# A change to a kernel

A Trainium2 kernel in raw Bass. Each change is traced through the code before it is run; then its result is given, and at the end why.

## The inputs

From the reference program:

~~~python
D_MODEL = 1024
BATCH = 1
SEQ = 512
DEPTH = 1
DEC_BATCH = 8
DEC_SEQ = 1
PAST_LEN = 4096
PAGE_SIZE = 128
D_MIX = D_MODEL
D_POOL = D_MIX // 4
D_CONV = D_MIX // 4
D_LRU = D_MIX // 2
D_IN = D_POOL + 2 * D_CONV + 2 * D_LRU
SPLITS = (D_POOL, D_POOL + D_CONV, D_POOL + 2 * D_CONV, D_POOL + 2 * D_CONV + D_LRU)
POOL_WINDOWS = (2, 4, 8, 16)
N_POOL_GROUPS = len(POOL_WINDOWS)
POOL_GROUP = D_POOL // N_POOL_GROUPS
POOL_BUF = max(POOL_WINDOWS) - 1
CONV_WIDTH = 31
CONV_BUF = CONV_WIDTH - 1
LRU_CONV_WIDTH = 4
LRU_BUF = LRU_CONV_WIDTH - 1
LRU_HEADS = 8
LRU_HEAD_DIM = D_LRU // LRU_HEADS
LRU_C = 8.0
N_EXPERTS = 32
TOP_K = 4
D_FF = D_MODEL
SWIGLU_ALPHA = 1.702
SWIGLU_LIMIT = 7.0
MOE_BLOCK = 128
RMS_EPS = 1e-6
LN_EPS = 1e-5
kernel_name = "hybrid_pool_conformer_rglru_moe_decoder_step"
~~~

The reference program's inputs, by name, type and shape:

~~~text
x_prompt: float32 [1, 512, 1024]
x_sample: float32 [8, 1, 1024]
state_pool: float32 [1, 8, 15, 256]
state_conv: float32 [1, 8, 30, 256]
state_lru_conv: float32 [1, 8, 3, 512]
state_lru_h: float32 [1, 8, 512]
c_prompt: float32 [1, 1024]
c_sample: float32 [8, 1024]
ada_w: float32 [1, 1024, 6144]
ada_b: float32 [1, 6144]
norm1_g: float32 [1, 1024]
w_in: float32 [1, 1024, 1792]
pool_w: float32 [1, 4, 64, 64]
pool_scale: float32 [1, 256]
conv_dw: float32 [1, 31, 256]
conv_b: float32 [1, 256]
conv_ln_g: float32 [1, 256]
conv_ln_b: float32 [1, 256]
lru_conv_w: float32 [1, 4, 512]
lru_conv_b: float32 [1, 512]
lru_wa: float32 [1, 8, 64, 64]
lru_ba: float32 [1, 512]
lru_wx: float32 [1, 8, 64, 64]
lru_bx: float32 [1, 512]
lru_lambda: float32 [1, 512]
w_out: float32 [1, 1024, 1024]
norm2_g: float32 [1, 1024]
router_w: float32 [1, 1024, 32]
router_b: float32 [1, 32]
moe_w_gate: float32 [1, 32, 1024, 1024]
moe_b_gate: float32 [1, 32, 1024]
moe_w_up: float32 [1, 32, 1024, 1024]
moe_b_up: float32 [1, 32, 1024]
moe_w_down: float32 [1, 32, 1024, 1024]
moe_b_down: float32 [1, 32, 1024]
final_g: float32 [1024]
~~~

## The kernel

This version passes the check below. Parts that the changes do not touch are left out, as marked.

~~~python
from contextlib import ExitStack
import concourse.bass as bass
from concourse import mybir
F32 = mybir.dt.float32
F32R = mybir.dt.float32r
I32 = mybir.dt.int32
U32 = mybir.dt.uint32
ALU = mybir.AluOpType
ACT = mybir.ActivationFunctionType
AX = mybir.AxisListType
P = 128
D = 1024
KC = D // P
SEQ, NB = 512, 8
TOK = SEQ + NB
TT = SEQ // P + 1
ROWS = [P] * (TT - 1) + [NB]
NC = NB + 1
D_POOL, D_CONV, D_LRU = 256, 256, 512
D_IN = D_POOL + 2 * D_CONV + 2 * D_LRU
PB, CB, LB = 15, 30, 3
CW, LW = 31, 4
E, K, DFF = 32, 4, 1024
K_PE = 2
XTRA = 16
TASKS = E + XTRA
CH = 2048
R_LO, R_HI = 8, 4
ADA_A = 8
WIN = D_IN // 256
ADA_B = 16
WOUT = 4
C_WIN, C_ADAB, C_WOUT = ADA_A, ADA_A + WIN, ADA_A + WIN + ADA_B
C_MOE = C_WOUT + WOUT
PER = 12
FIRST = 8
HI2 = 6
LO_POOL = (1, 4, 7, 10)
N_AT = 60
GLU_MAX = 6.99995324
USED0, LO0 = 16, 8
PRM_LOADS, BC_LOADS = 22, 9
WOUT_AT = {5: (0,), 6: (1, 2), 7: (3,)}
WIN_ORDER = [1, 2, 3, 4, 0, 5, 6]
RMS_EPS, LN_EPS = 1e-6, 1e-5
def trunk_program(nc, x_prompt, x_sample, state_pool, state_conv, state_lru_conv, state_lru_h, c_prompt, c_sample,
# ... lines 47 to 51 left out
    top = nc.sbuf_usable_end
    def place(start, *items):
        out, at = [], base + start
        for name, shape, dt in items:
            out.append(nc.alloc_sbuf_tensor_at(name, shape, dt, offset=at))
            n = 4
            for s in shape[1:]:
                n *= s
            at += -(-n // 32) * 32
        assert at <= top, (name, at, top)
        return out, at - base
    (w_lo, w_hi), X0 = place(0, ("w_lo", [P, R_LO, CH], F32R), ("w_hi", [P, R_HI, CH], F32R))
    (raw,), _ = place(0, ("raw", [P, R_LO, CH], F32))
    (ident, tri, ones, iota1, pmod, prmT, etab, bsel, cols, task_i, cT, tokv, wts, wfull, adab), XC = place(
        X0, ("ident", [P, P], F32), ("tri", [P, P], F32), ("ones", [P, P], F32), ("iota1", [P, P], F32),
        ("pmod", [P, P], F32), ("prmT", [P, 112], F32), ("etab", [P, TASKS + 2], F32), ("bsel", [12, 12, NC], F32),
        ("cols", [P, 64], F32), ("task_i", [1, 64], I32), ("cT", [P, KC, NC], F32), ("tokv", [P, TT, K], F32),
        ("wts", [P, TT, K], F32), ("wfull", [P, TT, E], F32), ("adab", [12, 512], F32))
    A0 = XC
    (hT_hi, hT_lo), W0 = place(A0, ("hT_hi", [P, KC, TOK], F32R), ("hT_lo", [P, KC, TOK], F32R))
    (oT, oS), OEND = place(A0, ("oT", [P, TT - 1, 2, KC, P], F32R), ("oS", [P, 2, KC, NB], F32R))
    assert OEND <= W0
    (bias_raw, scr1), _ = place(A0, ("bias_raw", [2 * E, 2 * DFF], F32), ("scr1", [P, D], F32))
    (W,), Z0 = place(W0, ("W", [P, 10, TOK], F32))
    (x1,), _ = place(W0, ("x1", [P, TT, D], F32))
    PW = PB + SEQ
    (tail,), _ = place(W0, ("tail", [38, 3 * 512], F32))
    (modA, cv, lr, ng, c_all, st_pool, st_conv, st_lru, st_h, hf, mT, hs), Z1 = place(
        Z0, ("modA", [NC, 2048], F32), ("cv", [35, D_CONV], F32), ("lr", [8, D_LRU], F32), ("ng", [1, D], F32),
        ("c_all", [NC, D], F32), ("st_pool", [NB * PB, D_POOL], F32),
        ("st_conv", [NB * PB, 2, D_CONV], F32), ("st_lru", [NB * LB, D_LRU], F32), ("st_h", [NB, D_LRU], F32),
        ("hf", [P, 2, TOK], F32), ("mT", [P, 2 * KC, NC], F32), ("hs", [P, KC, NB], F32))
    (u_pool, a_conv, v_conv, sg_conv, x_lru, g_lru), B0 = place(
        Z0, ("u_pool", [P, 2, PB + TOK], F32), ("a_conv", [P, 2, CB + TOK], F32), ("v_conv", [P, 2, TOK], F32),
        ("sg_conv", [P, 2, TOK], F32), ("x_lru", [P, 4, LB + TOK], F32), ("g_lru", [P, 4, TOK], F32))
    (bd_pool, bd_a, bd_x, modst, sT_conv, sT_pool, sT_lru, sT_h, h_tail, rc16,
# ... lines 88 to 94 left out
    (btab,), _ = place(B2, ("btab", [P, 2 * DFF], F32R))
# ... lines 96 to 116 left out
    (raw2,), _ = place(N0 + 4096, ("raw2", [P, 4, CH], F32))
# ... lines 118 to 127 left out
    mod_d = nc.dram_tensor("mod_scratch", (NC, 4 * D), F32).ap()
    x2_d = nc.dram_tensor("x2_scratch", (TT * P, D), F32).ap()
    h2_d = nc.dram_tensor("h2_scratch", (TOK, D), F32).ap()
    y_d = nc.dram_tensor("y_scratch", (TOK * K, D), F32).ap()
    ctx = ExitStack()
    with ctx:
        psum = ctx.enter_context(nc.psum_tensor("psum", [P, 8, 512], F32))
        bk = [psum[:, i, :] for i in range(8)]
        def pair(i):
            return psum[:, i:i + 2, 0:TOK // 2]
        def two(ap):
            return ap.rearrange("p (h n) -> p h n", h=2)
        def sem(name):
            return ctx.enter_context(nc.semaphore(name))
        raw_full = [sem(f"raw_full{i}") for i in range(R_LO)]
        hi_done, lo_done, chunk_used = sem("hi_done"), sem("lo_done"), sem("chunk_used")
# ... lines 144 to 160 left out
        pool_in, pool_ps, oT_done = sem("pool_in"), sem("pool_ps"), sem("oT_done")
# ... lines 162 to 164 left out
        x2_loaded, wo_ps, x2_done, x2_spill = sem("x2_loaded"), sem("wo_ps"), sem("x2_done"), sem("x2_spill")
        sd2_done, h2_ready, h2_spill, h2T_ps, h2T_done, logit_ps = (
            sem("sd2_done"), sem("h2_ready"), [sem("h2_spill0"), sem("h2_spill1")], sem("h2T_ps"), sem("h2T_done"), sem("logit_ps"))
        exp_in, exp_done, o_split, mu_ps, pp_done, slots_done, idx_ps, tables_done = (
            sem("exp_in"), sem("exp_done"), sem("o_split"), sem("mu_ps"), sem("pp_done"), sem("slots_done"),
            sem("idx_ps"), sem("tables_done"))
# ... lines 171 to 181 left out
        def cvp(row, m):
            return prmT[:, 35 * m + row:35 * m + row + 1]
        def lrp(row, m):
            return prmT[:, 70 + 8 * m + row:70 + 8 * m + row + 1]
        WO_BANK = (6, 4)
        N1G = 102
        EPS, LNEPS, SSQ, RSTD, SP8, SAVE, SSQ2, SD2, WCOL = 0, 1, 2, 8, 14, 30, 32, 44, 50
        def halves(ap):
            return ap.rearrange("p (k n) -> p k n", k=4)
        def wide(ap):
            return ap.rearrange("p (k n) -> p k n", k=KC)
        def z_wait(eng, z):
            if z % 2:
                eng.wait_ge(chunk_used, C_WIN + z // 2 + 1)
            else:
                eng.wait_ge(z_ps, z // 2 + 1)
        def split_no(c):
            return c - ADA_A if c < C_ADAB else c - ADA_A - ADA_B
        def hi_slot(c):
            return w_hi[:, split_no(c) % R_HI, :]
        def at(s, c):
            if isinstance(s, int):
                if c < 0:
                    return at(s - 1, c + PER)
                return USED0 + (c + 1 if s == 0 else PER * s - (PER - FIRST) + c + 1)
            return s * PER + (USED0 + c + 1 - (PER - FIRST))
        def last_at(n, c):
            return n * PER + (USED0 + c + 1 - PER)
        def lo_at(s, c):
            by_pool = sum(j <= c for j in LO_POOL)
            first = sum(j < FIRST for j in LO_POOL)
            if c in LO_POOL:
                return m_lop, by_pool if isinstance(s, int) and s == 0 else \
                    s * len(LO_POOL) + (first - len(LO_POOL) + by_pool)
            of = PER - len(LO_POOL)
            return m_lo, LO0 + c + 1 - by_pool if isinstance(s, int) and s == 0 else \
                s * of + (LO0 + FIRST - first - of + c + 1 - by_pool)
        def last_lo_at(n, c):
            sem_, count = lo_at(n, c)
            early = sum(j < FIRST for j in LO_POOL)
            return sem_, count - (early if c in LO_POOL else FIRST - early)
        def m_raw(c):
            return raw[:, c, :] if c < R_LO else raw2[:, c - R_LO, :]
        def m_wlo(c):
            return w_lo[:, c, :] if c < R_LO else w_lo2[:, c - R_LO, :]
        def m_whi(c):
            return w_hi[:, c % HI2, :] if c % HI2 < R_HI else w_hi2[:, c % HI2 - R_HI, :]
        def full(s, c):
            return s * 16 + 16 if c < FIRST else s * 16
        def tasks(eng, cycle):
            cycle(0)
            cycle(1)
            with eng.Fori(2, E) as s:
                cycle(s)
            eng.wait_ge(tables_done, 1)
            n = eng.value_load(task_i[0:1, N_AT:N_AT + 1], min_val=E, max_val=TASKS)
            with eng.Fori(E, TASKS) as s:
                with eng.If(s < n):
                    cycle(s)
            return n
        def wo_wait(eng, t):
            if t == TT - 1:
                eng.wait_ge(chunk_used, C_WOUT + WOUT)
            else:
                eng.wait_ge(wo_ps, t + 1)
        def o_parts(hl, kk):
            return oT[:, :, hl, kk, :], oS[:, hl, kk, :]
        def by_tile(ap):
            return ap[:, 0:SEQ].rearrange("p (t c) -> p t c", c=P), ap[:, SEQ:TOK]
        block = ctx.enter_context(nc.Block())
        @block.sync
        def _(sp):
            sp.dma_start(c_all[0:NB, :], c_sample).then_inc(c_loaded, 16)
            sp.dma_start(c_all[NB:NC, :], c_prompt).then_inc(c_loaded, 16)
            sp.dma_start(adab[:, :], ada_b[0].rearrange("(n c) -> n c", c=512)).then_inc(adab_loaded, 16)
            loads = [0]
            def load_p(dst, src):
                sp.dma_start(dst, src).then_inc(prm_loaded, 16)
                loads[0] += 1
            def small_loads():
                load_p(cv[0:CW, :], conv_dw[0])
                load_p(cv[31:32, :], conv_b)
# ... lines 264 to 283 left out
                assert loads[0] == PRM_LOADS
            def load(c, src):
                slot = c % R_LO
                if c >= R_LO:
                    sp.wait_ge(chunk_used, c - R_LO + 1)
                sp.dma_start(raw[:, slot, :].rearrange("p (k n) -> p k n", k=src.shape[1]), src)\
                    .then_inc(raw_full[slot], 16)
            ada = ada_w[0].rearrange("(k p) n -> p k n", p=P)
            win = w_in[0].rearrange("(k p) n -> p k n", p=P)
# ... lines 293 to 311 left out
            def rows_of(mat, e, j):
                if isinstance(e, int):
                    m = mat[0, e].rearrange("(k p) n -> p k n", p=P)
                else:
                    m = mat[0, bass.ds(e, 1)].rearrange("o (k p) n -> p (o k) n", p=P)
                return m[:, 2 * j:2 * j + 2, :]
            def m_load(c, src):
                sp.dma_start(m_raw(c).rearrange("p (k n) -> p k n", k=2), src).then_inc(m_full[c], 16)
            def gate_up(s, e):
                for c in range(FIRST):
                    if isinstance(s, int) and s == 0:
                        sp.wait_ge(chunk_used, C_MOE)
                    else:
                        sp.wait_ge(m_used, at(s, c - PER))
                    m_load(c, rows_of((moe_w_gate, moe_w_up)[c // 4], e, c % 4))
            def down(s, e):
                for c in range(FIRST, PER):
                    if isinstance(s, int) and s == 1:
                        sp.wait_ge(tables_done, 1)
                    else:
                        sp.wait_ge(m_used, at(s, c - PER))
                    m_load(c, rows_of(moe_w_down, e, c % 4))
# ... lines 334 to 375 left out
        def _(g):
            n_chain = [0]
            def link(ins):
                n_chain[0] += 1
                ins.then_inc(pool_chain, 1)
                g.wait_ge(pool_chain, n_chain[0])
            g.memset(bd_pool[:, :, :], 0.0)
# ... lines 383 to 420 left out
            A, B = v_conv, sg_conv
# ... lines 422 to 425 left out
            link(tt(A[:, :, 0:SEQ], u_pool[:, :, PB:PB + SEQ], u_pool[:, :, PB - 1:PB + SEQ - 1], ALU.add))
            def double(dst, src, q, m, w):
                link(g.tensor_copy(dst[q, m, 0:w], src[q, m, 0:w]))
                link(tt(dst[q, m, w:SEQ], src[q, m, w:SEQ], src[q, m, 0:SEQ - w], ALU.add))
# ... lines 430 to 432 left out
            double(A, B, all_, 1, 4)
            double(B, A, low_, 1, 8)
            for q, m, s in ((top_, 0, A), (low_, 0, B), (top_, 1, A), (low_, 1, B)):
                inv = cols[q, WCOL + m:WCOL + m + 1]
                link(tt(head[q, :], s[q, m, 0:16], rc16[q, m, :], ALU.mult))
                link(g.tensor_scalar(A[q, m, 0:SEQ], s[q, m, 0:SEQ], inv, None, ALU.mult))
                link(g.tensor_copy(A[q, m, 0:16], head[q, :]))
                link(g.tensor_scalar(A[q, m, SEQ:TOK], win_s[q, m, :], inv, None, ALU.mult))
                link(tt(A[q, m, :], A[q, m, :], u_pool[q, m, PB:PB + TOK], ALU.subtract))
            g.memset(head[:, :], 0.0).then_inc(pool_d_done, 1)
            def lru_out(m):
                j = m % 2
                g.wait_ge(mix_done, m + 2)
                g.wait_ge(z_ev, m + 9)
                link(tt(W[:, 4 + j, :], W[:, 2 + j, :], g_lru[:, m, :], ALU.mult))
                for o, w in zip(o_parts(0, 4 + m), by_tile(W[:, 4 + j, :])):
                    link(g.tensor_copy(o, w))
                for lo_, hi_, w in zip(o_parts(1, 4 + m), o_parts(0, 4 + m), by_tile(W[:, 4 + j, :])):
                    ins = tt(lo_, w, hi_.bitcast(F32), ALU.subtract)
                ins.then_inc(oT_done, 1)
            z_wait(g, 13)
            lru_out(0)
            lru_out(1)
            lru_out(2)
            lru_out(3)
            g.wait_ge(mod_out, 128)
            g.wait_ge(tail_ps, 1)
            g.wait_ge(o_split, 4)
            g.wait_ge(oT_done, 4)
            g.dma_start(x2[:, 0:TT - 1, :], x_prompt[0].rearrange("(t p) d -> p t d", p=P)).then_inc(x2_loaded, 16)
            g.dma_start(x2[0:NB, TT - 1, :], x_sample.rearrange("b s d -> (b s) d")).then_inc(x2_loaded, 16)
            for dst, src in ((g1b, 0), (sh2b, 1), (A2b, 2)):
                g.dma_start(dst[:, :], mod_d[NB:NC, src * D:(src + 1) * D].to_broadcast([P, D])).then_inc(bc_loaded, 16)
            for dst, src in ((g1s, 0), (sh2s, 1), (A2s, 2)):
                g.dma_start(dst[:, :], mod_d[0:NB, src * D:(src + 1) * D]).then_inc(bc_loaded, 16)
            g.dma_start(h2f[:, 0, :], norm2_g.to_broadcast([P, D])).then_inc(bc_loaded, 16)
            g.dma_start(rw[:, :, :], router_w[0].rearrange("(k p) e -> p k e", p=P)).then_inc(bc_loaded, 16)
            g.dma_start(rbb[:, :], router_b.to_broadcast([P, E])).then_inc(bc_loaded, 16)
            for t in range(TT):
                g.wait_ge(x2_done, 2 * t + 2)
                g.dma_start(x2_d[t * P:t * P + ROWS[t], :], x2[0:ROWS[t], t, :]).then_inc(x2_spill, 16)
            g.wait_ge(x2_spill, 16 * TT)
            g.wait_ge(h2_ready, TT)
            link(g.memset(xrow[:, :], 0.0))
            def lo(s, c, last=False):
                g.wait_ge(m_hi, last_at(s, c) if last else at(s, c))
                tt(m_wlo(c), m_raw(c), m_whi(c).bitcast(F32), ALU.subtract).then_inc(m_lop, 1)
            h2_last, y_last = g.to_reg(TOK - 1), g.to_reg(TOK * K - 1)
            def gather(i, count):
                at_ = slice(i, i + 1) if isinstance(i, int) else bass.ds(i, 1)
                g.tensor_copy(gcur[:, :], gidx[:, at_]).then_inc(cur_done, 1)
                g.wait_ge(cur_done, count)
                g.sem_inc(cur_set, 1)
                g.indirect_dma_start(
                    out=xrow[:, :], out_offset=None, in_=h2_d,
                    in_offset=bass.IndirectOffsetOnAxis(ap=gcur[:, 0:1], axis=0),
                    bounds_check=h2_last, oob_is_err=False).then_inc(x_rows, 16)
            def scatter(i, count):
                at_ = slice(i, i + 1) if isinstance(i, int) else bass.ds(i, 1)
                g.tensor_copy(scur[:, :], sidx[:, at_]).then_inc(cur_done, 1)
                g.wait_ge(cur_done, count)
                g.sem_inc(cur_set, 1)
                g.indirect_dma_start(
                    out=y_d, out_offset=bass.IndirectOffsetOnAxis(ap=scur[:, 0:1], axis=0), in_=yst[:, :],
                    in_offset=None, bounds_check=y_last, oob_is_err=False).then_inc(y_out, 16)
# ... lines 498 to 526 left out
        def _(act):
            ac = nc.scalar
            n_chain = [0]
            def link(ins):
                n_chain[0] += 1
                ins.then_inc(act_chain, 1)
                act.wait_ge(act_chain, n_chain[0])
            def hi(c):
                slot, use = c % R_LO, c // R_LO
                act.wait_ge(raw_full[slot], 16 * (use + 1))
                if split_no(c) >= R_HI:
                    before = c - R_HI if c < C_WOUT else c - R_HI - ADA_B
                    act.wait_ge(chunk_used, before + 1)
                ac.activation(hi_slot(c), raw[:, slot, :], ACT.Copy).then_inc(hi_done, 1)
            act.wait_ge(c_loaded, 32)
            ac.activation(modA[0:NC, 0:D], c_all[:, :], ACT.Sigmoid).then_inc(silu_done, 1)
            def small_parameters():
                act.wait_ge(prm_ps, 1)
                link(ac.activation(prmT[:, 0:110], bk[6][:, 0:110], ACT.Copy))
                act.wait_ge(st_ps, 1)
                ac.activation(sT_pool[:, :, :].rearrange("p a b -> p (a b)"), bk[5][:, 0:240], ACT.Copy)
                ac.activation(sT_lru[:, :, :].rearrange("p a b -> p (a b)"), bk[5][:, 240:336], ACT.Copy)
                ac.activation(sT_h[:, :, :].rearrange("p a b -> p (a b)"), bk[5][:, 336:368], ACT.Copy)
                link(ac.activation(sT_conv[:, :, :].rearrange("p a b -> p (a b)"), bk[7][:, 0:480], ACT.Copy))
                link(ac.activation(cols[:, SP8:SP8 + 4], prmT[:, 77:78 + 24:8], ACT.Abs))
                ac.activation(cols[:, SP8 + 4:SP8 + 8], cols[:, SP8:SP8 + 4], ACT.Exp, scale=-1.0).then_inc(prm_done, 1)
            def squares():
                act.wait_ge(x_loaded, 32)
                act.wait_ge(consts_done, 1)
                for t in range(TT):
                    link(ac.activation(scr1[0:ROWS[t], :], x1[0:ROWS[t], t, :], ACT.Square,
                                       accum_out=cols[0:ROWS[t], SSQ + t:SSQ + t + 1]))
                ac.activation(cols[:, RSTD:RSTD + TT], cols[:, SSQ:SSQ + TT], ACT.Sqrt, scale=1.0 / D,
                              bias=cols[:, EPS:EPS + 1]).then_inc(ss1_done, 1)
            for n in range(4):
                act.wait_ge(chunk_used, 2 * n + 2)
                if n == 0:
                    act.wait_ge(cT_done, 1)
# ... lines 565 to 580 left out
            def z_tile():
                z_wait(act, zi[0])
                zi[0] += 1
                return pair(2 * ((zi[0] - 1) % 2))
            def gates(m):
                j = m % 2
                act.wait_ge(gates_ps, m + 1)
                link(ac.activation(two(W[:, 2 + j, :]), pair(4), ACT.Sigmoid, bias=lrp(5, m)))
                ac.activation(two(W[:, 4 + j, :]), pair(6), ACT.Sigmoid, bias=lrp(6, m)).then_inc(gates_done, 1)
                ac.activation(W[:, 2 + j, :], W[:, 2 + j, :], ACT.Tanh, scale=cols[:, SP8 + m:SP8 + m + 1])\
                    .then_inc(lru_act, 1)
            def roots(m):
                act.wait_ge(lru_dve, m + 1)
                ac.activation(W[:, 2 + m % 2, :], W[:, 2 + m % 2, :], ACT.Sqrt, scale=4.0).then_inc(lru_sqrt, 1)
            for i in range(WIN):
                if i + 3 < WIN:
                    hi(C_WIN + i + 3)
                for j in range(2):
# ... lines 599 to 603 left out
                    if tile_ >= 10:
                        act.wait_ge(prm_done, 1)
                        ac.activation(two(g_lru[:, tile_ - 10, :]), src, ACT.Gelu_apprx_tanh).then_inc(z_ev, 1)
                    elif tile_ >= 6:
                        dst = x_lru[:, tile_ - 6, LB:LB + TOK]
                        ac.activation(two(dst), src, ACT.Copy).then_inc(z_ev, 1)
                    elif tile_ >= 4:
                        ac.activation(two(sg_conv[:, tile_ - 4, :]), src, ACT.Sigmoid).then_inc(z_ev, 1)
                    else:
                        ac.activation(two(v_conv[:, tile_ - 2, :]), src, ACT.Copy).then_inc(z_ev, 1)
                if i == 3:
                    gates(0)
# ... lines 616 to 620 left out
            for n in range(8):
                act.wait_ge(chunk_used, C_ADAB + 2 * n + 2)
                if n:
                    act.wait_ge(mod_out, 16 * n)
# ... lines 625 to 648 left out
                if n == 6:
                    act.wait_ge(oT_done, 4)
                    for m in range(2):
                        act.wait_ge(pool_ps, m + 1)
                        ac.activation(two(W[:, m, :]), pair(4 + 2 * m), ACT.Copy, scale=cvp(34, m))\
                            .then_inc(pool_in, 1)
            act.wait_ge(tail_ps, 1)
            act.wait_ge(o_split, 4)
            ac.activation(tail[0:23, 0:256], bk[0][0:23, 0:256], ACT.Copy)
            ac.activation(tail[0:38, 256:512], bk[0][0:38, 256:512], ACT.Copy)
# ... lines 659 to 661 left out
            for dst, src in ((pool_p[0, 0], tail[0:15, 0:256]), (pool_s[0, :, PB - 1, :], tail[15:23, 0:256]),
                             (conv_p[0, 0], tail[0:30, 256:512]), (conv_s[0, :, CB - 1, :], tail[30:38, 256:512]),
                             (lruc_p[0, 0], tail[0:3, 512:1024]), (lruc_s[0, :, LB - 1, :], tail[3:11, 512:1024]),
                             (lruh_p[0], tail[0:1, 1024:1536]), (lruh_s[0], tail[1:9, 1024:1536])):
                act.dma_start(dst, src).then_inc(tail_out, 16)
            def sq2(t, n):
                r = ROWS[t]
                act.wait_ge(x2_done, 2 * t + n + 1)
                link(ac.activation(bk[1][0:r, :], x2[0:r, t, 512 * n:512 * n + 512], ACT.Square,
                                   accum_out=cols[0:r, SSQ2 + 2 * t + n:SSQ2 + 2 * t + n + 1]))
# ... lines 672 to 687 left out
            def m_split(s, c, last=False):
                act.wait_ge(m_full[c], full(s, c))
                if last:
                    act.wait_ge(m_used, at(s, c - PER))
                elif not (isinstance(s, int) and s == 0 and c < HI2):
                    act.wait_ge(m_used, at(s, c) - HI2 if not (isinstance(s, int) and s == 1 and 2 <= c < HI2)
                                else at(0, c))
                ac.activation(m_whi(c), m_raw(c), ACT.Copy).then_inc(m_hi, 1)
            def x_even(i):
                act.wait_ge(xt_ps, i + 1)
                for h in range(2):
                    ac.activation(xg_hi[:, 4 * h:4 * h + 4, :].rearrange("p a b -> p (a b)"), bk[6 + h], ACT.Copy)\
                        .then_inc(xg_a, 1)
            def a_even(i):
                act.wait_ge(at_ps, i + 1)
                for h in range(2):
                    ac.activation(aT_hi[:, 4 * h:4 * h + 4, :].rearrange("p a b -> p (a b)"), bk[6 + h], ACT.Copy)\
                        .then_inc(aT_a, 1)
            def y_even(done, used):
                act.wait_ge(m_used, used)
                act.wait_ge(y_out, done)
                ac.activation(yst[:, 0:512], bk[4], ACT.Copy).then_inc(y_a, 1)
            def gated(s):
                act.wait_ge(m_used, at(s, 3))
                if not (isinstance(s, int) and s == 0):
                    act.wait_ge(act_done, s * 2)
                for h in range(2):
                    ac.activation(glu[:, 512 * h:512 * h + 512], bk[h], ACT.Gelu_apprx_sigmoid).then_inc(glu_done, 1)
# ... lines 716 to 752 left out
            def diagonals(t):
                r = ROWS[t]
                for j in range(K_PE):
                    ac.activation(diag[0:r, t % 2, j, 0:r], ident[0:r, 0:r], ACT.Copy, scale=wts[0:r, t, j:j + 1])\
                        .then_inc(diag_done, 1)
# ... lines 758 to 771 left out
        def _(dve):
            v = nc.vector
            n_chain = [0]
            def mark(ins):
                n_chain[0] += 1
                ins.then_inc(dve_chain, 1)
                return n_chain[0]
            def link(ins):
                dve.wait_ge(dve_chain, mark(ins))
            def lo(c):
                dve.wait_ge(hi_done, split_no(c) + 1)
                v.tensor_tensor(w_lo[:, c % R_LO, :], raw[:, c % R_LO, :], hi_slot(c).bitcast(F32),
                                ALU.subtract).then_inc(lo_done, 1)
            dve.wait_ge(silu_done, 1)
            v.tensor_tensor(c_all[:, :], c_all[:, :], modA[0:NC, 0:D], ALU.mult).then_inc(cT_ps, 1)
            dve.wait_ge(cT_ps, 2)
            src = bk[4][:, 0:KC * NC].rearrange("p (k c) -> p k c", k=KC)
            v.tensor_copy(cT[:, :, :], src).then_inc(cT_done, 1)
            dve.wait_ge(bias_loaded, 64)
            link(v.memset(btab[:, :].bitcast(F32), 0.0))
# ... lines 792 to 815 left out
            for k in range(KC):
                dve.wait_ge(h1_act, k + 1)
                link(v.tensor_copy(hT_hi[:, k, 0:SEQ], hf[:, k % 2, 0:SEQ]))
                v.tensor_tensor(hT_lo[:, k, 0:SEQ], hf[:, k % 2, 0:SEQ], hT_hi[:, k, 0:SEQ].bitcast(F32),
                                ALU.subtract).then_inc(hT_done, 1)
            u, w1, w2, w3 = (cols[:, SP8 + 4 * i:SP8 + 4 * i + 4] for i in (1, 2, 3, 0))
            link(v.tensor_scalar(w1, u, 2.0, None, ALU.add))
# ... lines 823 to 836 left out
            def short_conv(m):
                dve.wait_ge(z_ev, m + 5)
                if m >= 2:
                    dve.wait_ge(oT_done, m - 1)
                o = W[:, m % 2, :]
                S = sT_lru[:, m, :].rearrange("p (b r) -> p b r", b=NB)
                link(v.tensor_scalar(o[:, 0:SEQ], x_lru[:, m, 0:SEQ], lrp(0, m), lrp(4, m), ALU.mult, ALU.add))
                link(v.tensor_scalar(o[:, SEQ:TOK], S[:, :, 0], lrp(0, m), lrp(4, m), ALU.mult, ALU.add))
                for k in range(1, LW):
# ... lines 846 to 849 left out
                    if k < LW - 1:
                        link(ins)
                ins.then_inc(xc_done, 1)
            def before_root(m):
                xc, q, ii = (W[:, 2 * b + m % 2, :] for b in range(3))
                dve.wait_ge(lru_act, m + 1)
                dve.wait_ge(gates_done, m + 1)
                link(v.tensor_tensor(ii, ii, xc, ALU.mult))
                link(v.tensor_copy(cols[:, SAVE + m % 2:SAVE + m % 2 + 1], ii[:, 0:1]))
                k = mark(v.tensor_scalar(xc, q, 1.0, None, ALU.add))
                dve.wait_ge(dve_chain, k)
                v.reciprocal(xc, xc).then_inc(lru_dve, 1)
                dve.wait_ge(lru_dve, m + 1)
                link(v.tensor_tensor(ii, ii, xc, ALU.mult))
                link(v.tensor_scalar(xc, xc, 2.0, -1.0, ALU.mult, ALU.add))
            def after_root(m):
                xc, q, ii = (W[:, 2 * b + m % 2, :] for b in range(3))
                dve.wait_ge(lru_sqrt, m + 1)
                link(v.tensor_tensor(ii, ii, q, ALU.mult))
                link(v.tensor_copy(ii[:, 0:1], cols[:, SAVE + m % 2:SAVE + m % 2 + 1]))
                link(v.tensor_tensor_scan(q[:, 0:SEQ], xc[:, 0:SEQ], ii[:, 0:SEQ], 0.0, ALU.mult, ALU.add))
                link(v.tensor_tensor(q[:, SEQ:TOK], xc[:, SEQ:TOK], sT_h[:, m, :], ALU.mult))
                link(v.tensor_tensor(q[:, SEQ:TOK], q[:, SEQ:TOK], ii[:, SEQ:TOK], ALU.add))
                v.tensor_copy(h_tail[:, m, :], q[:, SEQ - 1:TOK]).then_inc(mix_done, 1)
            taps = [0]
            last = [0, 0]
            def conv_taps(n):
                for k in range(taps[0], min(taps[0] + n, CW)):
                    for m in range(2):
                        o = W[:, 6 + m, 0:SEQ]
                        if k == 0:
                            ins = v.tensor_scalar(o, a_conv[:, m, 0:SEQ], cvp(0, m), cvp(31, m), ALU.mult, ALU.add)
                        else:
                            dve.wait_ge(dve_chain, last[m])
                            ins = v.scalar_tensor_tensor(o, a_conv[:, m, k:k + SEQ], cvp(k, m), o, ALU.mult, ALU.add)
                        last[m] = mark(ins)
                taps[0] += n
            for i in range(WIN):
# ... lines 888 to 902 left out
                if i == 4:
                    for j in range(2):
                        z_wait(dve, 8 + j)
                        S = sT_pool[:, j, :].rearrange("p (b r) -> p b r", b=NB)
# ... lines 907 to 920 left out
            def conv_samples():
                for m in range(2):
                    S = sT_conv[:, m, :].rearrange("p (b r) -> p b r", b=NB)
                    wv = prmT[:, 35 * m:35 * m + CB].unsqueeze(1).to_broadcast([P, NB, CB])
                    tmp = W[:, 8, 0:NB * CB].rearrange("p (b r) -> p b r", b=NB)
                    o = W[:, 6 + m, SEQ:TOK]
                    link(v.tensor_tensor(tmp, S, wv, ALU.mult))
                    link(v.tensor_reduce(o, tmp, AX.X, ALU.add))
                    link(v.scalar_tensor_tensor(o, a_conv[:, m, CB + SEQ:CB + TOK], cvp(30, m), o, ALU.mult, ALU.add))
                    v.tensor_scalar(o, o, cvp(31, m), None, ALU.add).then_inc(conv_done, 1)
                    dve.wait_ge(conv_done, m + 1)
            def center():
                dve.wait_ge(mu_ps, 1)
                for m in range(2):
                    v.scalar_tensor_tensor(two(W[:, 6 + m, :]), pair(4), -1.0 / D_CONV, two(W[:, 6 + m, :]),
                                           ALU.mult, ALU.add).then_inc(centered, 1)
            def normalize():
                dve.wait_ge(centered, 2)
                dve.wait_ge(ln_sd, 1)
                link(v.reciprocal(W[:, 8, :], W[:, 8, :]))
                for m in range(2):
                    link(v.tensor_tensor(W[:, 6 + m, :], W[:, 6 + m, :], W[:, 8, :], ALU.mult))
                for m in range(2):
                    v.tensor_scalar(W[:, 6 + m, :], W[:, 6 + m, :], cvp(32, m), cvp(33, m), ALU.mult, ALU.add)\
                        .then_inc(ln_pre, 1)
            def o_split_of(kk, src):
                for o, w in zip(o_parts(0, kk), by_tile(src)):
                    link(v.tensor_copy(o, w))
                for lo_, hi_, w in zip(o_parts(1, kk), o_parts(0, kk), by_tile(src)):
                    ins = v.tensor_tensor(lo_, w, hi_.bitcast(F32), ALU.subtract)
                ins.then_inc(o_split, 1)
            def split_conv():
                for m in range(2):
                    dve.wait_ge(ln_sig, m + 1)
                    link(v.tensor_tensor(W[:, 6 + m, :], W[:, 6 + m, :], W[:, 8 + m, :], ALU.mult))
                    o_split_of(2 + m, W[:, 6 + m, :])
            def split_pool():
                for m in range(2):
                    dve.wait_ge(pool_in, m + 1)
                    o_split_of(m, W[:, m, :])
            for n in range(8):
                for i in WOUT_AT.get(n, ()):
                    lo(C_WOUT + i)
                if n == 0:
                    short_conv(2)
                    short_conv(3)
# ... lines 967 to 986 left out
            dve.wait_ge(bc_loaded, 16 * BC_LOADS)
            link(v.tensor_scalar(A2s[:, :], A2s[:, :], 1.0, None, ALU.add))
            link(v.tensor_scalar(A2b[:, :], A2b[:, :], 1.0, None, ALU.add))
            link(v.tensor_tensor(A2s[:, :], A2s[:, :], h2f[0:NB, 0, :], ALU.mult))
            link(v.tensor_tensor(A2b[:, :], A2b[:, :], h2f[:, 0, :], ALU.mult))
            for t in range(TT):
                r = ROWS[t]
                A2, sh2, g1 = (A2b, sh2b, g1b) if t < TT - 1 else (A2s, sh2s, g1s)
                hf2 = h2f[0:r, t % 2, :]
                if t >= 2:
                    dve.wait_ge(h2T_ps, t - 1)
                    dve.wait_ge(h2_spill[t % 2], 16 * (t // 2))
                wo_wait(dve, t)
                for n in range(2):
                    q = slice(512 * n, 512 * n + 512)
                    link(v.tensor_tensor(hf2[:, q], bk[WO_BANK[t % 2] + n][0:r, :], g1[0:r, q], ALU.mult))
                    v.tensor_tensor(x2[0:r, t, q], x2[0:r, t, q], hf2[:, q], ALU.add).then_inc(x2_done, 1)
                dve.wait_ge(x2_done, 2 * t + 2)
                sd = cols[0:r, SD2 + t:SD2 + t + 1]
                dve.wait_ge(sd2_done, t + 1)
                link(v.reciprocal(sd, sd))
                link(v.scalar_tensor_tensor(hf2, x2[0:r, t, :], sd, A2[0:r, :], ALU.mult, ALU.mult))
                v.tensor_tensor(hf2, hf2, sh2[0:r, :], ALU.add).then_inc(h2_ready, 1)
            dve.wait_ge(h2_ready, TT)
            link(v.memset(logit[:, :, :], 0.0))
            dve.wait_ge(logit_ps, TT)
            for t in range(TT):
                r = ROWS[t]
                link(v.tensor_tensor(logit[0:r, t, :], bk[0][0:r, E * t:E * t + E], rbb[0:r, :], ALU.add))
            for t in range(TT):
                link(v.max(v8[:, t, :], logit[:, t, :]))
# ... lines 1018 to 1088 left out
            def m_rest(s, c, last=False):
                dve.wait_ge(m_hi, last_at(s, c) if last else at(s, c))
                v.tensor_tensor(m_wlo(c), m_raw(c), m_whi(c).bitcast(F32), ALU.subtract).then_inc(m_lo, 1)
            def bias_rows(i):
                col = etab[:, i:i + 1] if isinstance(i, int) else etab[:, bass.ds(i, 1)]
                v.tensor_tensor(sel[:, :], pmod[:, :], col.to_broadcast([P, P]), ALU.is_equal).then_inc(sel_done, 1)
            def x_odd(i):
                for h in range(2):
                    dve.wait_ge(xg_a, i * 2 + (h + 1))
                    v.tensor_tensor(xg_lo[:, 4 * h:4 * h + 4, :].rearrange("p a b -> p (a b)"), bk[6 + h],
                                    xg_hi[:, 4 * h:4 * h + 4, :].rearrange("p a b -> p (a b)").bitcast(F32),
                                    ALU.subtract).then_inc(xg_d, 1)
            def a_odd(i1):
                for h in range(2):
                    dve.wait_ge(aT_a, i1 * 2 + (h + 1))
                    v.tensor_tensor(aT_lo[:, 4 * h:4 * h + 4, :].rearrange("p a b -> p (a b)"), bk[6 + h],
                                    aT_hi[:, 4 * h:4 * h + 4, :].rearrange("p a b -> p (a b)").bitcast(F32),
                                    ALU.subtract).then_inc(aT_d, 1)
            def y_odd(done, used):
                dve.wait_ge(m_used, used)
                dve.wait_ge(y_out, done)
                v.tensor_copy(yst[:, 512:D], bk[5]).then_inc(y_v, 1)
            def activate(s):
                dve.wait_ge(m_used, at(s, 7))
                for h in range(2):
                    v.tensor_scalar(ucl[:, 512 * h:512 * h + 512], bk[2 + h], 8.0, -6.0, ALU.min, ALU.max)\
                        .then_inc(u_done, 1)
                for h in range(2):
                    q = slice(512 * h, 512 * h + 512)
                    dve.wait_ge(u_done, s * 2 + (h + 1))
                    dve.wait_ge(glu_done, s * 2 + (h + 1))
                    v.scalar_tensor_tensor(actv[:, q], glu[:, q], GLU_MAX, ucl[:, q], ALU.min, ALU.mult)\
                        .then_inc(act_done, 1)
# ... lines 1122 to 1156 left out
            for t in range(TT):
                r, b = ROWS[t], t % 2
                g2 = g2b if t < TT - 1 else g2s
                A = acc[0:r, b, :]
# ... lines 1161 to 1181 left out
        def _(pe):
            mm = nc.tensor.matmul
            def three(out, lhi, llo, rhi, rlo, start, stop):
                mm(out, lhi, rhi, start=start, stop=False)
                mm(out, lhi, rlo, start=False, stop=False)
                return mm(out, llo, rhi, start=False, stop=stop)
            def turn(out, src, rows):
                return nc.tensor.transpose(out, src, ident[0:rows, 0:rows])
            pe.wait_ge(consts_done, 1)
# ... lines 1191 to 1194 left out
            def small_parameters():
# ... lines 1196 to 1212 left out
                last.then_inc(st_ps, 1)
            def chunk(c):
                pe.wait_ge(lo_done, split_no(c) + 1)
                return hi_slot(c), w_lo[:, c % R_LO, :]
            def ada_block(n, c):
# ... lines 1218 to 1225 left out
                for kh in range(2):
                    slot, use = (c + kh) % R_LO, (c + kh) // R_LO
                    pe.wait_ge(raw_full[slot], 16 * (use + 1))
                    for k in range(4):
                        last = mm(out, cT[:, 4 * kh + k, :], raw[:, slot, 512 * k:512 * k + 512], start=False,
                                  stop=(kh == 1 and k == 3))
                    last.then_inc(chunk_used, 1)
            pe.wait_ge(adab_loaded, 16)
            for n in range(4):
# ... lines 1235 to 1251 left out
            def z_tiles(i):
                whi, wlo = chunk(C_WIN + i)
                whi, wlo = wide(whi), wide(wlo)
                for j in range(2):
# ... lines 1256 to 1261 left out
                    for h in range(2):
                        out = psum[:, 2 * (z % 2) + h, 0:TOK // 2]
                        q = slice(TOK // 2 * h, TOK // 2 * h + TOK // 2)
                        for k in range(KC):
                            m = slice(P * j, P * j + P)
                            last = three(out, whi[:, k, m], wlo[:, k, m], hT_hi[:, k, q], hT_lo[:, k, q],
                                         k == 0, k == KC - 1)
                    last.then_inc(chunk_used if j else z_ps, 1)
            def channel_sums(b, w):
                for h in range(2):
                    q = slice(TOK // 2 * h, TOK // 2 * h + TOK // 2)
                    for m in range(2):
                        last = mm(psum[:, b + h, 0:TOK // 2], ones[:, :], W[:, w + m, q], start=(m == 0), stop=(m == 1))
                return last
            def gates(m):
                pe.wait_ge(xc_done, m + 1)
                if m:
                    pe.wait_ge(gates_done, m)
                for b, bd in ((4, bd_a), (6, bd_x)):
                    for h in range(2):
                        last = mm(psum[:, b + h, 0:TOK // 2], bd[:, m, :],
                                  W[:, m % 2, TOK // 2 * h:TOK // 2 * h + TOK // 2], start=True, stop=True)
                last.then_inc(gates_ps, 1)
            pe.wait_ge(hT_done, KC)
            for i in range(WIN):
                z_tiles(i)
# ... lines 1288 to 1322 left out
                last = turn(bk[2][0:9, m * P:m * P + P], h_tail[:, m, :], P)
            last.then_inc(tail_ps, 1)
            pe.wait_ge(o_split, 4)
            pe.wait_ge(oT_done, 4)
            pe.wait_ge(pool_in, 2)
            def project_out(t):
                r = ROWS[t]
                if t >= 2:
                    pe.wait_ge(x2_done, 2 * (t - 2) + 2)
                for n in range(2):
                    for kh in range(2):
                        whi, wlo = chunk(C_WOUT + 2 * n + kh)
                        for k in range(4):
                            q = slice(512 * k, 512 * k + 512)
                            kk = 4 * kh + k
                            ohi, olo = ((oT[:, t, hl, kk, :] for hl in range(2)) if t < TT - 1 else
                                        (oS[:, hl, kk, :] for hl in range(2)))
                            last = three(bk[WO_BANK[t % 2] + n][0:r, :], ohi, olo, whi[:, q], wlo[:, q],
                                         kk == 0, kk == KC - 1)
                        if t == TT - 1:
                            last.then_inc(chunk_used, 1)
                if t < TT - 1:
                    last.then_inc(wo_ps, 1)
            def turn_h(t):
                r = ROWS[t]
                pe.wait_ge(h2_ready, t + 1)
                if t:
                    pe.wait_ge(h2T_done, t)
                else:
                    pe.wait_ge(tail_read, 1)
                for k in range(KC):
                    last = turn(psum[:, 2 + k // 4, (k % 4) * P:(k % 4) * P + r], h2f[0:r, t % 2, k * P:k * P + P], r)
                last.then_inc(h2T_ps, 1)
            def router(t):
                r = ROWS[t]
                pe.wait_ge(h2T_done, t + 1)
                for k in range(KC):
                    last = mm(bk[0][0:r, E * t:E * t + E], h2T[:, k, 0:r], rw[:, k, :], start=(k == 0),
                              stop=(k == KC - 1))
                last.then_inc(logit_ps, 1)
            project_out(0)
            for t in range(1, TT):
                project_out(t)
                if t >= 2:
                    router(t - 2)
                turn_h(t - 1)
            router(TT - 2)
            turn_h(TT - 1)
            router(TT - 1)
            pe.wait_ge(pp_done, 1)
            for t in range(TT):
                for b in range(t):
                    mm(bk[5][:, E * t:E * t + E], ones[:, :], mask[:, b, :], start=(b == 0), stop=False)
                mm(bk[5][:, E * t:E * t + E], tri[:, :], mask[:, t, :], start=(t == 0), stop=True)
            for b in range(TT):
                last = mm(bk[5][:, E * TT:E * TT + E], ones[:, :], mask[:, b, :], start=(b == 0), stop=(b == TT - 1))
            last.then_inc(pp_done, 1)
            pe.wait_ge(slots_done, 1)
# ... lines 1381 to 1383 left out
            last.then_inc(idx_ps, 1)
            def turn_rows(src, done):
                for k in range(KC):
                    last = turn(bk[6 + k // 4][:, (k % 4) * P:(k % 4) * P + P], src[:, k * P:k * P + P], P)
                last.then_inc(done, 1)
            def products(s, c, b, lhi, llo, opens, closes, last=False):
# ... lines 1390 to 1398 left out
                for kk in range(2):
                    for n in range(2):
                        w = slice(D * kk + 512 * n, D * kk + 512 * n + 512)
                        ins = mm(bk[b + n], lhi[:, 2 * j + kk, :], m_wlo(c)[:, w], start=False,
                                 stop=closes and j == 3 and kk == 1)
                ins.then_inc(m_used, 1)
            def project(s, mat):
                for n in range(2):
                    mm(bk[2 * mat + n], sel[:, :], btab[:, DFF * mat + 512 * n:DFF * mat + 512 * n + 512],
                       start=True, stop=False)
                for c in range(4 * mat, 4 * mat + 4):
                    products(s, c, 2 * mat, xg_hi, xg_lo, False, True)
            def down(s, last=False):
                for c in range(FIRST, PER):
                    products(s, c, 4, aT_hi, aT_lo, True, True, last)
# ... lines 1414 to 1463 left out
_INS = ["x_prompt", "x_sample", "state_pool", "state_conv", "state_lru_conv", "state_lru_h", "c_prompt", "c_sample",
# ... lines 1465 to 1468 left out
_OUTS = [(1, SEQ, D), (NB, 1, D), (1, 1, PB, D_POOL), (1, 1, CB, D_CONV), (1, 1, LB, D_LRU), (1, 1, D_LRU),
         (1, NB, PB, D_POOL), (1, NB, CB, D_CONV), (1, NB, LB, D_LRU), (1, NB, D_LRU)]
def kernel(**inputs):
# ... lines 1472 to 1476 left out
    for name in _INS:
        a = np.ascontiguousarray(inputs[name])
        arrays[f"in_{name}"] = a
        args.append(nc.dram_tensor(f"in_{name}", a.shape, F32, kind="ExternalInput").ap())
    for i, shape in enumerate(_OUTS):
        args.append(nc.dram_tensor(f"out_{i}", shape, F32, kind="ExternalOutput").ap())
# ... lines 1483 to 1486 left out
~~~

## The check

Each version is built for the chip and then run in the instruction-level simulator with its race detector on. The run must end, and the outputs must be finite and agree with the reference within bounds. A version can fail by a data race, a semaphore race, a deadlock, NaN or inf, wrong values, a read of memory that it has not written, or a refusal by the build. The simulator fills memory that was never written with NaN and refuses most reads of bytes that still belong to an earlier tile.

## Change 1, to the kernel above

~~~diff
--- before.py
+++ after.py
@@ -69,7 +69,7 @@
         ("wts", [P, TT, K], F32), ("wfull", [P, TT, E], F32), ("adab", [12, 512], F32))
     A0 = XC
     (hT_hi, hT_lo), W0 = place(A0, ("hT_hi", [P, KC, TOK], F32R), ("hT_lo", [P, KC, TOK], F32R))
-    (oT, oS), OEND = place(A0, ("oT", [P, TT - 1, 2, KC, P], F32R), ("oS", [P, 2, KC, NB], F32R))
+    (oT, oS, _), OEND = place(A0, ("oT", [P, TT - 1, 2, KC, P], F32R), ("oS", [P, KC, NB], F32), ("oS_pad", [P, KC, NB], F32))
     assert OEND <= W0
     (bias_raw, scr1), _ = place(A0, ("bias_raw", [2 * E, 2 * DFF], F32), ("scr1", [P, D], F32))
     (W,), Z0 = place(W0, ("W", [P, 10, TOK], F32))
@@ -244,8 +244,6 @@
                 eng.wait_ge(chunk_used, C_WOUT + WOUT)
             else:
                 eng.wait_ge(wo_ps, t + 1)
-        def o_parts(hl, kk):
-            return oT[:, :, hl, kk, :], oS[:, hl, kk, :]
         def by_tile(ap):
             return ap[:, 0:SEQ].rearrange("p (t c) -> p t c", c=P), ap[:, SEQ:TOK]
         block = ctx.enter_context(nc.Block())
@@ -445,11 +443,10 @@
                 g.wait_ge(mix_done, m + 2)
                 g.wait_ge(z_ev, m + 9)
                 link(tt(W[:, 4 + j, :], W[:, 2 + j, :], g_lru[:, m, :], ALU.mult))
-                for o, w in zip(o_parts(0, 4 + m), by_tile(W[:, 4 + j, :])):
-                    link(g.tensor_copy(o, w))
-                for lo_, hi_, w in zip(o_parts(1, 4 + m), o_parts(0, 4 + m), by_tile(W[:, 4 + j, :])):
-                    ins = tt(lo_, w, hi_.bitcast(F32), ALU.subtract)
-                ins.then_inc(oT_done, 1)
+                rows, samples = by_tile(W[:, 4 + j, :])
+                link(g.tensor_copy(oT[:, :, 0, 4 + m, :], rows))
+                link(g.tensor_copy(oS[:, 4 + m, :], samples))
+                tt(oT[:, :, 1, 4 + m, :], rows, oT[:, :, 0, 4 + m, :].bitcast(F32), ALU.subtract).then_inc(oT_done, 1)
             z_wait(g, 13)
             lru_out(0)
             lru_out(1)
@@ -944,11 +941,11 @@
                     v.tensor_scalar(W[:, 6 + m, :], W[:, 6 + m, :], cvp(32, m), cvp(33, m), ALU.mult, ALU.add)\
                         .then_inc(ln_pre, 1)
             def o_split_of(kk, src):
-                for o, w in zip(o_parts(0, kk), by_tile(src)):
-                    link(v.tensor_copy(o, w))
-                for lo_, hi_, w in zip(o_parts(1, kk), o_parts(0, kk), by_tile(src)):
-                    ins = v.tensor_tensor(lo_, w, hi_.bitcast(F32), ALU.subtract)
-                ins.then_inc(o_split, 1)
+                rows, samples = by_tile(src)
+                link(v.tensor_copy(oT[:, :, 0, kk, :], rows))
+                link(v.tensor_copy(oS[:, kk, :], samples))
+                v.tensor_tensor(oT[:, :, 1, kk, :], rows, oT[:, :, 0, kk, :].bitcast(F32), ALU.subtract)\
+                    .then_inc(o_split, 1)
             def split_conv():
                 for m in range(2):
                     dve.wait_ge(ln_sig, m + 1)
@@ -999,7 +996,13 @@
                 wo_wait(dve, t)
                 for n in range(2):
                     q = slice(512 * n, 512 * n + 512)
-                    link(v.tensor_tensor(hf2[:, q], bk[WO_BANK[t % 2] + n][0:r, :], g1[0:r, q], ALU.mult))
+                    if t < TT - 1:
+                        link(v.tensor_tensor(hf2[:, q], bk[WO_BANK[t % 2] + n][0:r, :], g1[0:r, q], ALU.mult))
+                    else:
+                        for j in (2 * n, 2 * n + 1):
+                            q4 = slice(256 * j, 256 * j + 256)
+                            link(v.tensor_tensor(hf2[:, q4], bk[WO_BANK[0]][32 * j:32 * j + NB, 0:256], g1[0:r, q4],
+                                                 ALU.mult))
                     v.tensor_tensor(x2[0:r, t, q], x2[0:r, t, q], hf2[:, q], ALU.add).then_inc(x2_done, 1)
                 dve.wait_ge(x2_done, 2 * t + 2)
                 sd = cols[0:r, SD2 + t:SD2 + t + 1]
@@ -1335,14 +1338,20 @@
                         for k in range(4):
                             q = slice(512 * k, 512 * k + 512)
                             kk = 4 * kh + k
-                            ohi, olo = ((oT[:, t, hl, kk, :] for hl in range(2)) if t < TT - 1 else
-                                        (oS[:, hl, kk, :] for hl in range(2)))
+                            ohi, olo = oT[:, t, 0, kk, :], oT[:, t, 1, kk, :]
                             last = three(bk[WO_BANK[t % 2] + n][0:r, :], ohi, olo, whi[:, q], wlo[:, q],
                                          kk == 0, kk == KC - 1)
-                        if t == TT - 1:
+                last.then_inc(wo_ps, 1)
+            def project_samples():
+                pe.wait_ge(x2_done, 2 * (TT - 3) + 2)
+                for kk in range(KC):
+                    for j in range(4):
+                        slot = (C_WOUT + 2 * (j // 2) + kk // 4) % R_LO
+                        q = 512 * (kk % 4) + 256 * (j % 2)
+                        last = mm(bk[WO_BANK[0]][32 * j:32 * j + NB, 0:256], oS[:, kk, :], raw[:, slot, q:q + 256],
+                                  start=(kk == 0), stop=(kk == KC - 1))
+                        if kk == KC - 1:
                             last.then_inc(chunk_used, 1)
-                if t < TT - 1:
-                    last.then_inc(wo_ps, 1)
             def turn_h(t):
                 r = ROWS[t]
                 pe.wait_ge(h2_ready, t + 1)
@@ -1362,7 +1371,10 @@
                 last.then_inc(logit_ps, 1)
             project_out(0)
             for t in range(1, TT):
-                project_out(t)
+                if t < TT - 1:
+                    project_out(t)
+                else:
+                    project_samples()
                 if t >= 2:
                     router(t - 2)
                 turn_h(t - 1)
~~~

### Trace

1. The hunks, in order.
   - Placement: `oS` goes from `[P, 2, KC, NB]` F32R to `[P, KC, NB]` F32, plus an unused `oS_pad` of the same size.
   - `o_parts` is removed.
   - `lru_out` (GpSimd): copies to `oT` high and `oS`, one subtract for `oT` low, and `oT_done`.
   - `o_split_of` (DVE): the same shape of change, with `o_split`.
   - DVE tile loop: at t=4 it reads bank 6 at partitions 32j:32j+8, columns 0:256, for j=0..3.
   - `project_out`: increments `wo_ps` always, with no sample branch.
   - New `project_samples` (PE): fp32 matmuls of `oS` by `raw[:, slot, q:q + 256]`, four `chunk_used` increments.
   - Driver loop: calls `project_samples` at t=4.

2. Placement in bytes. The old `oS` was 2·8·8·4 = 512 bytes. The new one is 256 plus a 256-byte pad, each a multiple of 32. OEND is unchanged, so `assert OEND <= W0` holds as it did.

3. Does every `oS` byte have a writer before PE reads it? `lru_out(m)` writes kk = 4..7, `o_split_of` writes kk = 2, 3 (`split_conv`) and 0, 1 (`split_pool`). Each copy is inside `link`, whose wait on the chain semaphore finishes before the subtract that raises `oT_done` or `o_split`. PE runs `pe.wait_ge(o_split, 4)` and `pe.wait_ge(oT_done, 4)` ahead of the projection. All eight kk are written and ordered. The samples are no longer split; fp32 operands make that unnecessary. The printed uses of `o_parts` are all replaced.

4. Semaphore counts. `wo_ps` rises at t = 0, 1, 2, 3, reaching 4 as before, and `wo_wait` for t ≤ 3 asks t+1. For t=4 it asks `chunk_used` ≥ C_WOUT + WOUT. WIN = 1792/256 = 7, C_ADAB = 15, C_WOUT = 31, so 35 is needed. `project_samples` increments at kk=7 for j=0, 1, 2, 3, giving 31+4 = 35. The page on TensorE says matmuls complete in program order, so 35 means all four outputs are in. MoE loads wait on C_MOE = 35, so slots 7, 0, 1, 2 are not overwritten under the reads. No deadlock appears.

5. Is bank 6 free at t=4? `pe.wait_ge(x2_done, 2 * (TT - 3) + 2)` is 6, meaning that DVE has finished tile 2, the earlier user of banks 6 and 7. The old call waited 2·(4-2)+2 = 6, the same number. Tile 3 is in banks 4 and 5, which DVE may still be reading; PE writes only bank 6.

6. Do four interleaved groups in one bank spoil each other's accumulation? Outputs begin at partitions 0, 32, 64, 96, eight rows each. The Trainium skill's PSUM page says a start clears has_written bits over the bank times only the quadrants written, and that groups in different quadrants are independent. For kk=0, j=0..3 each clears its own quadrant; kk=1..7 add. Each j covers 256 fp32 columns, within one bank. All four use the full 128 contraction rows, so no two row tiles meet in the bank. The start partitions are legal column tiles.

7. Are the DVE reads legal and mapped right? Each instruction has one PSUM input `[8, 256]` in quadrant j and one SBUF input `g1[0:8, q4]`. With only one SBUF tensor input, the two-quadrant hazard does not arise. n=0 takes j=0, 1 (columns 0..511), n=1 takes j=2, 3 (512..1023); each is linked before the add into `x2`. This matches the producers.

8. Weight indices. For j=0, kk=0: slot 31 % 8 = 7, q=0. For j=1, kk=5: slot 32 % 8 = 0, q = 512+256 = 768. For j=3, kk=7: slot (31+2+1) % 8 = 2, q = 1536+256 = 1792, end 2048. In `project_out`, chunk C_WOUT + 2n + kh with columns 512k holds the same block. The addressing picks the right chunk position.

9. What do the bytes of `raw[:, slot, :]` hold at that time? Placement: `(w_lo, w_hi), X0 = place(0, ("w_lo", [P, R_LO, CH], F32R), ...)` and `(raw,), _ = place(0, ("raw", [P, R_LO, CH], F32))`. Both start at offset 0 with shape [128, 8, 2048] and four-byte elements. Slot s is bytes 8192·s onward in either, so `raw` slot s and `w_lo` slot s are the same memory.

10. Who writes these slots last before PE reads? Sync loads the weight. ScalarE's `hi(c)` writes `hi_slot(c)` from raw, leaving raw intact. Then DVE's `lo(c)` runs `v.tensor_tensor(w_lo[:, c % R_LO, :], raw[:, c % R_LO, :], hi_slot(c).bitcast(F32), ALU.subtract)`, in place: the slot becomes W − hi(W). `WOUT_AT = {5: (0,), 6: (1, 2), 7: (3,)}` does that for all four output chunks. Slots 7, 0, 1, 2 all hold residuals.

11. Could PE reach the slots before the in-place subtract? `project_out(0)` precedes, and each `chunk(c)` does `pe.wait_ge(lo_done, split_no(c) + 1)`, up to chunk 34, split_no = 34-8-16 = 10, so `lo_done` ≥ 11. By `project_samples` every subtract has landed. There is therefore no race: the read is well ordered, of initialised finite bytes, and always of the residual. `ada_block` can use `raw` directly because its chunks are not split; the output chunks are split.

12. Effect. For samples, bank 6 receives o·(W − hi(W)) where o·W is wanted; the high part in `w_hi` is never multiplied. The residual is only the rounding left by the high copy, so the projected mixer contribution almost vanishes. `x2` for the eight sample rows becomes nearly the bare input, and `h2`, the router logits and possibly the expert choices follow. The sample output carries a finite error about the size of the whole gated mixer branch. Prompt rows still use `three` with both parts and remain right.

13. Weighing. Synchronisation, bank state, quadrants, space and counts close in steps 2 to 8. The fault in steps 9 to 12 is certain on every schedule, with no NaN and no unordered access. The remaining doubt is whether the build takes fp32 column-tiled matmuls and whether the gate is large enough for the bounds to notice. Forecast: the run should end with finite sample outputs that disagree with the reference.

Verdict before the run: it gives wrong values (chance of passing: 4 in 100).

### Result

The version read memory that it had not written, or went out of bounds.

~~~text
RuntimeError: Attempt to read data for sbuf tensor raw_51 (id: 8) accessed memory that's potentially conflicting with
  - w_lo_49 (line 56, 
~~~

## Trying a fix

Steps 9 to 12 found it. The message, cut after `line 56`, names `raw_51`, the tensor `project_samples` reads, and `w_lo_49`, which owns those bytes. The repair must supply both surviving parts of each weight; `chunk` returns them, and `.bitcast(F32)` keeps the unsplit fp32 samples.

~~~diff
--- before.py
+++ after.py
@@ -1347,8 +1347,10 @@
                 for kk in range(KC):
                     for j in range(4):
-                        slot = (C_WOUT + 2 * (j // 2) + kk // 4) % R_LO
+                        parts = chunk(C_WOUT + 2 * (j // 2) + kk // 4)
                         q = 512 * (kk % 4) + 256 * (j % 2)
-                        last = mm(bk[WO_BANK[0]][32 * j:32 * j + NB, 0:256], oS[:, kk, :], raw[:, slot, q:q + 256],
-                                  start=(kk == 0), stop=(kk == KC - 1))
+                        for h, w in enumerate(parts):
+                            last = mm(bk[WO_BANK[0]][32 * j:32 * j + NB, 0:256], oS[:, kk, :],
+                                      w[:, q:q + 256].bitcast(F32), start=(kk == 0 and h == 0),
+                                      stop=(kk == KC - 1 and h == 1))
                         if kk == KC - 1:
                             last.then_inc(chunk_used, 1)
~~~

Each group now adds o·hi and o·lo, read through `w_hi` and `w_lo`, which own their bytes until `chunk_used` reaches 35. The start is on the first high product, the stop on the last low one, and the four increments follow the last reads. The space does not change. The risk left is what the first stop hid: fp32 groups open together in four quadrants of bank 6, and their reads at partitions 32, 64 and 96. That leaves success likely. Chance of passing: 82 in 100.

The patched version passed the check.

The pass confirms that reading both parts under their own names ends the refusal and gives sample outputs within bounds, with four fp32 groups open in bank 6; the patched version was not run on a chip. It cures the fault: the missing high product is added. The `chunk` waits are already met, so they add no order. It gives up the single weight read: 64 sample matmuls replace 32.

## Why change 1 failed

The deciding rule is the check's stated one, that most reads of bytes that still belong to an earlier tile are refused. Before the change, `project_out` took the output chunks only through `chunk(c)`, for the samples too, and `ada_block` reads `raw` for chunks it uses without a split.

A chip would be harmed too, by the code's arithmetic: the slots hold W − hi(W), so the sample rows would lose the `w_hi` term. No run shows those values.

The trace in hindsight. Steps 9 to 11 reached the real fault: the overlap, the in-place subtract and its certainty. Step 11 is right that the read is well ordered and of "initialised finite bytes", but neither it nor step 13 asked under which name those bytes were last written. They were written as `w_lo`, and no write under the name `raw` came after. The trace assumed that aliased bytes are readable under either name.

Step 13 then forecast that "the run should end with finite sample outputs". The check's own text says that the simulator "refuses most reads of bytes that still belong to an earlier tile". The two `place(0, ...)` calls, together with `lo(c)` as last writer, put this read under that rule. The refusal comes when the matmul is executed, before any output can be compared. The value error of step 12 is right for a machine without that check, but was not run.

Step 13 also doubted the column-tiled fp32 matmuls. The patched version keeps them and passed, which bears out steps 6 and 7 in the simulator. The slots of step 8, the counts of step 4 and the `lo_done` bound of step 11 hold.

To carry over. When a new operand reads a buffer placed over another, find the last writer of those bytes and its name. If it wrote under the other name, this simulator refuses most such reads, this matmul's included, before any wrong value reaches the comparison.
